# Non-zero starting count for three TensorE progress semaphores, with the waits of all engines shifted to match

A Trainium2 kernel in raw Bass, reviewed for correctness before it was run.

## The reference

~~~python
import jax, jax.numpy as jnp
from jax import lax
import numpy as np
D_MODEL = 1024
BATCH = 1
SEQ = 256
DEPTH = 2
HEAD_DIM = 64
ROPE_THETA = 10000.0
Q_BLOCK = 128
MLA_HEADS = 4
MLA_NOPE = 64
MLA_ROPE = 32
MLA_V = 64
MLA_Q_LORA = 256
MLA_KV_LORA = 128
MOBA_HEADS = 6
MOBA_BLOCK = 256
MOBA_TOPK = 3
MOBA_Q_CHUNK = 32
DIL_HEADS = 6
DIL_PAIRS = ((128, 1), (512, 4), (2048, 16))
MLA_W = MLA_HEADS * MLA_V
MOBA_W = MOBA_HEADS * HEAD_DIM
DIL_W = DIL_HEADS * HEAD_DIM
MIX_W = MLA_W + MOBA_W + DIL_W
SPLITS = (MLA_Q_LORA, MLA_KV_LORA, MLA_ROPE, 3 * MOBA_W, 3 * DIL_W)
N_IN = sum(SPLITS)
N_EXPERTS = 64
N_GROUPS = 8
EXP_PER_GROUP = N_EXPERTS // N_GROUPS
TOP_K = 2
D_EXPERT = 256
MOE_BLOCK = 128
ALPHA = (2 * DEPTH) ** 0.25
BETA = (8 * DEPTH) ** -0.25
LN_EPS = 1e-5
RMS_EPS = 1e-6
kernel_name = "hymba_mla_moba_dilated_grouped_moe"
def layer_norm(x, g, b):
    xf = x.astype(jnp.float32)
    mu = xf.mean(-1, keepdims=True)
    var = jnp.square(xf - mu).mean(-1, keepdims=True)
    return ((xf - mu) * lax.rsqrt(var + LN_EPS) * g + b).astype(x.dtype)
def rms_norm(x, g):
    xf = x.astype(jnp.float32)
    return (xf * lax.rsqrt(jnp.square(xf).mean(-1, keepdims=True) + RMS_EPS) * g).astype(x.dtype)
def rope_tables(n_pos, dim):
    inv = ROPE_THETA ** (-jnp.arange(0, dim, 2, dtype=jnp.float32) / dim)
    ang = jnp.arange(n_pos, dtype=jnp.float32)[:, None] * inv[None, :]
    return jnp.cos(ang), jnp.sin(ang)
def apply_rope(x, cos, sin):
    x1, x2 = jnp.split(x.astype(jnp.float32), 2, axis=-1)
    return jnp.concatenate([x1 * cos - x2 * sin, x2 * cos + x1 * sin], axis=-1).astype(x.dtype)
def causal_dense_attention(q, k, v):
    B, H, S, Dk = q.shape
    scale = Dk ** -0.5
    kpos = jnp.arange(S)
    def one_block(i):
        qb = lax.dynamic_slice_in_dim(q, i * Q_BLOCK, Q_BLOCK, axis=2)
        s = jnp.einsum('bhqd,bhkd->bhqk', qb, k, preferred_element_type=jnp.float32) * scale
        qpos = i * Q_BLOCK + jnp.arange(Q_BLOCK)
        s = jnp.where(kpos[None, :] <= qpos[:, None], s, -jnp.inf)
        p = jax.nn.softmax(s, axis=-1)
        return jnp.einsum('bhqk,bhkd->bhqd', p.astype(v.dtype), v)
    o = lax.map(one_block, jnp.arange(S // Q_BLOCK))
    return o.transpose(1, 2, 0, 3, 4).reshape(B, H, S, v.shape[-1])
def mla_attention(c_q, c_kv, k_r, q_norm, w_uq, kv_norm, w_ukv):
    B, S, _ = c_q.shape
    cos, sin = rope_tables(S, MLA_ROPE)
    q = (rms_norm(c_q, q_norm) @ w_uq).reshape(B, S, MLA_HEADS, MLA_NOPE + MLA_ROPE).transpose(0, 2, 1, 3)
    q = jnp.concatenate([q[..., :MLA_NOPE], apply_rope(q[..., MLA_NOPE:], cos, sin)], axis=-1)
    kv = (rms_norm(c_kv, kv_norm) @ w_ukv).reshape(B, S, MLA_HEADS, MLA_NOPE + MLA_V).transpose(0, 2, 1, 3)
    k_rope = apply_rope(k_r[:, None], cos, sin)
    k = jnp.concatenate([kv[..., :MLA_NOPE], jnp.broadcast_to(k_rope, (B, MLA_HEADS, S, MLA_ROPE))], axis=-1)
    v = kv[..., MLA_NOPE:]
    return causal_dense_attention(q, k, v)
def moba_attention(q, k, v):
    B, H, S, hd = q.shape
    n_kb = -(-S // MOBA_BLOCK)
    pad = ((0, 0), (0, 0), (0, n_kb * MOBA_BLOCK - S), (0, 0))
    kb = jnp.pad(k, pad).reshape(B, H, n_kb, MOBA_BLOCK, hd)
    vb = jnp.pad(v, pad).reshape(B, H, n_kb, MOBA_BLOCK, hd)
    k_mean = kb.astype(jnp.float32).mean(axis=3)
    gate = jnp.einsum('bhsd,bhnd->bhsn', q.astype(jnp.float32), k_mean)
    q_blk = jnp.arange(S) // MOBA_BLOCK
    gate = jnp.where(jnp.arange(n_kb)[None, :] < q_blk[:, None], gate, -jnp.inf)
    n_sel = min(MOBA_TOPK, n_kb)
    _, g_idx = lax.top_k(gate, n_sel)
    slot_ok = jnp.arange(n_sel)[None, :] < q_blk[:, None]
    bi = jnp.arange(B)[:, None, None, None]
    hi = jnp.arange(H)[None, :, None, None]
    scale = hd ** -0.5
    n_sk = n_sel * MOBA_BLOCK
    def one_chunk(c):
        s0 = c * MOBA_Q_CHUNK
        qc = lax.dynamic_slice_in_dim(q, s0, MOBA_Q_CHUNK, axis=2)
        idx = lax.dynamic_slice_in_dim(g_idx, s0, MOBA_Q_CHUNK, axis=2)
        ok = lax.dynamic_slice_in_dim(slot_ok, s0, MOBA_Q_CHUNK, axis=0)
        ks = kb[bi, hi, idx]
        vs = vb[bi, hi, idx]
        s_sel = jnp.einsum('bhqd,bhqnkd->bhqnk', qc, ks, preferred_element_type=jnp.float32) * scale
        s_sel = jnp.where(ok[None, None, :, :, None], s_sel, -jnp.inf).reshape(B, H, MOBA_Q_CHUNK, n_sk)
        own = s0 // MOBA_BLOCK
        k_own = lax.dynamic_slice_in_dim(kb, own, 1, axis=2)[:, :, 0]
        v_own = lax.dynamic_slice_in_dim(vb, own, 1, axis=2)[:, :, 0]
        s_own = jnp.einsum('bhqd,bhkd->bhqk', qc, k_own, preferred_element_type=jnp.float32) * scale
        qpos = s0 + jnp.arange(MOBA_Q_CHUNK)
        kpos = own * MOBA_BLOCK + jnp.arange(MOBA_BLOCK)
        s_own = jnp.where(kpos[None, :] <= qpos[:, None], s_own, -jnp.inf)
        p = jax.nn.softmax(jnp.concatenate([s_sel, s_own], axis=-1), axis=-1).astype(v.dtype)
        p_sel = p[..., :n_sk].reshape(B, H, MOBA_Q_CHUNK, n_sel, MOBA_BLOCK)
        return (jnp.einsum('bhqnk,bhqnkd->bhqd', p_sel, vs)
                + jnp.einsum('bhqk,bhkd->bhqd', p[..., n_sk:], v_own))
    o = lax.map(one_chunk, jnp.arange(S // MOBA_Q_CHUNK))
    return o.transpose(1, 2, 0, 3, 4).reshape(B, H, S, hd)
def dilated_attention(q, k, v):
    B, H, S, hd = q.shape
    scale = hd ** -0.5
    outs, lses = [], []
    for window, dil in DIL_PAIRS:
        W = window // dil
        unit = dil * W
        S_pad = -(-S // unit) * unit
        L = S_pad // dil
        nb = L // W
        def to_sub(t):
            t = jnp.pad(t, ((0, 0), (0, 0), (0, S_pad - S), (0, 0)))
            return t.reshape(B, H, L, dil, hd).transpose(0, 1, 3, 2, 4)
        def band(t):
            tp = jnp.pad(to_sub(t), ((0, 0), (0, 0), (0, 0), (W, 0), (0, 0))).reshape(B, H, dil, nb + 1, W, hd)
            return jnp.concatenate([tp[:, :, :, :-1], tp[:, :, :, 1:]], axis=4)
        qb = to_sub(q).reshape(B, H, dil, nb, W, hd)
        kw, vw = band(k), band(v)
        s = jnp.einsum('bhrnqd,bhrnkd->bhrnqk', qb, kw, preferred_element_type=jnp.float32) * scale
        ki = jnp.arange(2 * W) - W
        delta = jnp.arange(W)[:, None] - ki[None, :]
        key_abs = jnp.arange(nb)[:, None, None] * W + ki[None, None, :]
        valid = ((delta >= 0) & (delta <= W))[None] & (key_abs >= 0)
        s = jnp.where(valid[None, None, None], s, -jnp.inf)
        m = s.max(axis=-1, keepdims=True)
        e = jnp.exp(s - m)
        l = e.sum(axis=-1, keepdims=True)
        o = jnp.einsum('bhrnqk,bhrnkd->bhrnqd', e, vw.astype(jnp.float32)) / l
        lse = m + jnp.log(l)
        def back(t):
            return t.reshape(B, H, dil, L, t.shape[-1]).transpose(0, 1, 3, 2, 4).reshape(B, H, S_pad, t.shape[-1])[:, :, :S]
        outs.append(back(o))
        lses.append(back(lse))
    w = jax.nn.softmax(jnp.stack(lses, axis=0), axis=0)
    return (w * jnp.stack(outs, axis=0)).sum(axis=0).astype(q.dtype)
def hybrid_mixer(x, w_in, q_norm, w_uq, kv_norm, w_ukv, w_out):
    B, S, _ = x.shape
    h = x @ w_in
    offs = np.cumsum(SPLITS)[:-1].tolist()
    c_q, c_kv, k_r, qkv_b, qkv_c = jnp.split(h, offs, axis=-1)
    cos, sin = rope_tables(S, HEAD_DIM)
    def heads(t, n):
        return t.reshape(B, S, n, HEAD_DIM).transpose(0, 2, 1, 3)
    qb, kb, vb = [heads(t, MOBA_HEADS) for t in jnp.split(qkv_b, 3, axis=-1)]
    qc, kc, vc = [heads(t, DIL_HEADS) for t in jnp.split(qkv_c, 3, axis=-1)]
    o_a = mla_attention(c_q, c_kv, k_r, q_norm, w_uq, kv_norm, w_ukv)
    o_b = moba_attention(apply_rope(qb, cos, sin), apply_rope(kb, cos, sin), vb)
    o_c = dilated_attention(apply_rope(qc, cos, sin), apply_rope(kc, cos, sin), vc)
    o = jnp.concatenate([o_a, o_b, o_c], axis=1).transpose(0, 2, 1, 3).reshape(B, S, MIX_W)
    return o @ w_out
def route(xf, router_w, router_b):
    T = xf.shape[0]
    s = jax.nn.sigmoid((xf @ router_w).astype(jnp.float32))
    sb = (s + router_b.astype(jnp.float32)).reshape(T, N_GROUPS, EXP_PER_GROUP)
    g_sel = jnp.argmax(lax.top_k(sb, 2)[0].sum(-1), axis=-1)
    in_grp = sb[jnp.arange(T), g_sel]
    _, j = lax.top_k(in_grp, TOP_K)
    e_idx = g_sel[:, None] * EXP_PER_GROUP + j
    s_sel = jnp.take_along_axis(s, e_idx, axis=1)
    return e_idx, s_sel / s_sel.sum(-1, keepdims=True)
def moe_ffn(x, router_w, router_b, w1, w3, w2):
    B, S, D = x.shape
    T = B * S
    xf = x.reshape(T, D)
    e_idx, gates = route(xf, router_w, router_b)
    A = T * TOP_K
    e_flat = e_idx.reshape(A)
    t_flat = jnp.repeat(jnp.arange(T), TOP_K)
    order = jnp.argsort(e_flat)
    e_s, t_s, g_s = e_flat[order], t_flat[order], gates.reshape(A)[order]
    counts = jnp.bincount(e_flat, length=N_EXPERTS)
    start = jnp.cumsum(counts) - counts
    padded = (counts + MOE_BLOCK - 1) // MOE_BLOCK * MOE_BLOCK
    pend = jnp.cumsum(padded)
    dest = (pend - padded)[e_s] + (jnp.arange(A) - start[e_s])
    n_rows = A + N_EXPERTS * MOE_BLOCK
    n_blk = n_rows // MOE_BLOCK
    row_tok = jnp.full((n_rows,), T, jnp.int32).at[dest].set(t_s.astype(jnp.int32))
    row_gate = jnp.zeros((n_rows,), x.dtype).at[dest].set(g_s.astype(x.dtype))
    blk_exp = jnp.minimum(jnp.searchsorted(pend, jnp.arange(n_blk) * MOE_BLOCK, side='right'), N_EXPERTS - 1)
    x_pad = jnp.concatenate([xf, jnp.zeros((1, D), x.dtype)], axis=0)
    def one_block(args):
        toks, e = args
        xb = x_pad[toks]
        hb = jax.nn.silu(xb @ w1[e]) * (xb @ w3[e])
        return hb @ w2[e]
    y_rows = lax.map(one_block, (row_tok.reshape(n_blk, MOE_BLOCK), blk_exp)).reshape(n_rows, D)
    y = jax.ops.segment_sum(y_rows * row_gate[:, None], row_tok, num_segments=T + 1)[:T]
    return y.reshape(B, S, D)
def setup_inputs(seed: int = 0) -> dict:
    key = jax.random.key(seed)
    ks = jax.random.split(key, 17)
    def nrm(k, shape, scale):
        return jax.random.normal(k, shape, jnp.float32) * scale
    x = nrm(ks[0], (BATCH, SEQ, D_MODEL), 1.0)
    col = jnp.concatenate([
        jnp.ones((MLA_Q_LORA + MLA_KV_LORA + MLA_ROPE + 2 * MOBA_W,), jnp.float32),
        jnp.full((MOBA_W,), BETA, jnp.float32),
        jnp.ones((2 * DIL_W,), jnp.float32),
        jnp.full((DIL_W,), BETA, jnp.float32)])
    w_in = nrm(ks[1], (DEPTH, D_MODEL, N_IN), D_MODEL ** -0.5) * col
    mla_q_norm = 1.0 + nrm(ks[2], (DEPTH, MLA_Q_LORA), 0.02)
    mla_w_uq = nrm(ks[3], (DEPTH, MLA_Q_LORA, MLA_HEADS * (MLA_NOPE + MLA_ROPE)), MLA_Q_LORA ** -0.5)
    mla_kv_norm = 1.0 + nrm(ks[4], (DEPTH, MLA_KV_LORA), 0.02)
    kv_col = jnp.tile(jnp.concatenate([jnp.ones((MLA_NOPE,), jnp.float32), jnp.full((MLA_V,), BETA, jnp.float32)]), MLA_HEADS)
    mla_w_ukv = nrm(ks[5], (DEPTH, MLA_KV_LORA, MLA_HEADS * (MLA_NOPE + MLA_V)), MLA_KV_LORA ** -0.5) * kv_col
    w_out = nrm(ks[6], (DEPTH, MIX_W, D_MODEL), MIX_W ** -0.5 * BETA)
    ln1_g = 1.0 + nrm(ks[7], (DEPTH, D_MODEL), 0.02)
    ln1_b = nrm(ks[8], (DEPTH, D_MODEL), 0.02)
    router_w = nrm(ks[9], (D_MODEL, N_EXPERTS), D_MODEL ** -0.5)
    router_b = nrm(ks[10], (N_EXPERTS,), 0.01)
    moe_w1 = nrm(ks[11], (DEPTH, N_EXPERTS, D_MODEL, D_EXPERT), D_MODEL ** -0.5)
    moe_w3 = nrm(ks[12], (DEPTH, N_EXPERTS, D_MODEL, D_EXPERT), D_MODEL ** -0.5)
    moe_w2 = nrm(ks[13], (DEPTH, N_EXPERTS, D_EXPERT, D_MODEL), D_EXPERT ** -0.5 * BETA)
    ln2_g = 1.0 + nrm(ks[14], (DEPTH, D_MODEL), 0.02)
    ln2_b = nrm(ks[15], (DEPTH, D_MODEL), 0.02)
    return {"x": x, "w_in": w_in, "mla_q_norm": mla_q_norm, "mla_w_uq": mla_w_uq,
            "mla_kv_norm": mla_kv_norm, "mla_w_ukv": mla_w_ukv, "w_out": w_out,
            "ln1_g": ln1_g, "ln1_b": ln1_b, "router_w": router_w, "router_b": router_b,
            "moe_w1": moe_w1, "moe_w3": moe_w3, "moe_w2": moe_w2,
            "ln2_g": ln2_g, "ln2_b": ln2_b}
def reference(x, w_in, mla_q_norm, mla_w_uq, mla_kv_norm, mla_w_ukv, w_out, ln1_g, ln1_b,
              router_w, router_b, moe_w1, moe_w3, moe_w2, ln2_g, ln2_b):
    for l in range(DEPTH):
        mix = hybrid_mixer(x, w_in[l], mla_q_norm[l], mla_w_uq[l], mla_kv_norm[l], mla_w_ukv[l], w_out[l])
        x = layer_norm(ALPHA * x + mix, ln1_g[l], ln1_b[l])
        ffn = moe_ffn(x, router_w, router_b, moe_w1[l], moe_w3[l], moe_w2[l])
        x = layer_norm(ALPHA * x + ffn, ln2_g[l], ln2_b[l])
    return x
_drawn_inputs = setup_inputs
def setup_inputs(seed=0):
    import zlib
    import numpy as np
    out = dict(_drawn_inputs(seed))
    spreads = {}
    factors = {'mla_q_norm': 8.0, 'mla_kv_norm': 8.0}
    for name, (base, spread) in spreads.items():
        noise = np.random.default_rng([zlib.crc32(name.encode()), seed]).standard_normal(out[name].shape)
        drawn = base * np.exp(spread * noise) if base else spread * noise
        out[name] = __import__('jax').numpy.asarray(drawn.astype(out[name].dtype))
    for name, factor in factors.items():
        out[name] = (out[name] * factor).astype(out[name].dtype)
    return out
~~~

## The kernel before

This version passed the check below.

Parts that the change does not touch are left out, as marked.

~~~python
import numpy as np
DEPTH, SEQ, DM = 2, 256, 1024
P = 128
NT = SEQ // P
ROPE_THETA = 10000.0
MLA_HEADS, NOPE, ROPE, VDIM = 4, 64, 32, 64
Q_LORA, KV_LORA = 256, 128
HEADS, HD = 6, 64
GW = HEADS * HD
N_IN = Q_LORA + KV_LORA + ROPE + 6 * GW
QK = NOPE + ROPE
DC = DM // P
NE, NG, EPG, FE = 64, 8, 8, 256
BLK = 32
NB = P // BLK
BATCHES = NE // NB
MAX_ROUNDS = SEQ // BLK
ALPHA = (2 * DEPTH) ** 0.25
LN_EPS, RMS_EPS = 1e-5, 1e-6
NEG = -1e30
SK = P + SEQ
C0 = Q_LORA + KV_LORA + ROPE
IN_COLS = [(0, C0)] + [(C0 + i * GW, GW) for i in range(6)]
OUT_COLS = [(0, 352), (352, 352), (704, 320)]
DVE_STEPS = 106
DIL_PAIRS = ((128, 1), (512, 4), (2048, 16))
# ... lines 27 to 56 left out
def program(nc, a, consts, const_at, out):
# ... lines 58 to 61 left out
    ALU, ACT = mybir.AluOpType, mybir.ActivationFunctionType
    X = mybir.AxisListType.X
# ... lines 64 to 71 left out
    with ctx:
        def sb(name, cols, dt=F):
            return ctx.enter_context(nc.sbuf_tensor(name, [P, cols], dt))
        CT = sb("constants", consts.shape[1])
        router = sb("router", DC * NE)[:, :].rearrange("p (c e) -> p c e", c=DC)
        router_bias = sb("router_bias", NE)
        x = sb("x", NT * DM)[:, :].rearrange("p (t d) -> p t d", t=NT)
        w13 = sb("w13_ring", NB * 2 * DC * FE)[:, :].rearrange("p (k m c f) -> p k m c f", k=NB, m=2, c=DC)
        w2r = sb("w2_ring", NB * 2 * DM)[:, :].rearrange("p (k c d) -> p k c d", k=NB, c=2)
        stream = sb("stream", 2 * DC * C0)[:, :].rearrange("p (s n) -> p s n", s=2)
        xT_mem = sb("xT", DC * SEQ)
# ... lines 83 to 91 left out
            at[0] += n
            return v
        qaT = part(MLA_HEADS * SEQ).rearrange("p (h t) -> p h t", h=MLA_HEADS)
        kaT = part(MLA_HEADS * SEQ).rearrange("p (h t) -> p h t", h=MLA_HEADS)
        va = part(NT * MLA_HEADS * VDIM).rearrange("p (t h d) -> p t h d", t=NT, h=MLA_HEADS)
        kT = [part(3 * SEQ).rearrange("p (i t) -> p i t", i=3) for g in range(2)]
        vg = [part(NT * GW).rearrange("p (t n) -> p t n", t=NT) for g in range(2)]
        soft = at[0]
        scores = [part(SK) for i in range(2)]
        probs = [part(SK) for i in range(2)]
        probsT = [part(SK) for i in range(2)]
        at[0] = soft
        c0 = part(NT * C0).rearrange("p (t n) -> p t n", t=NT)
        w_uq = part(2 * MLA_HEADS * QK).rearrange("p (c n) -> p c n", c=2)
        w_ukv = part(MLA_HEADS * (NOPE + VDIM))
        at[0] = 0
        xg = part(DC * P).rearrange("p (c s) -> p c s", c=DC)
        partial = part(NB * 2 * FE).rearrange("p (k n) -> p k n", k=NB)
        chosen = part(NT * P).rearrange("p (t s) -> p t s", t=NT)
        gated = part(NT * P).rearrange("p (t s) -> p t s", t=NT)
        scatter = part(NT * P)
        eg, hn = part(FE), part(FE)
        hT = part(2 * P).rearrange("p (c s) -> p c s", c=2)
        y_rows = part(DM)
        ez, sg, sbias, v1, v2, key, sel1, sel2, gate, pos = [
            part(NT * NE).rearrange("p (t e) -> p t e", t=NT) for i in range(10)]
        top8 = part(NT * NG * 8).rearrange("p (t g k) -> p t g k", t=NT, g=NG)
        g2, gkey, gsel = [part(NT * NG).rearrange("p (t g) -> p t g", t=NT) for i in range(3)]
        assert at[0] <= 8192, at
        temps = sb("temps", 3456)
        qan = temps[:, 0:768].rearrange("p (t h d) -> p t h d", t=NT, h=MLA_HEADS)
        kan = temps[:, 768:1536].rearrange("p (t h d) -> p t h d", t=NT, h=MLA_HEADS)
        cqT = temps[:, 1536:2048].rearrange("p (c t) -> p c t", c=2)
        ckvT = temps[:, 2048:2304]
        roped = [temps[:, 2304 + GW * i:2304 + GW * (i + 1)] for i in range(2)]
        rot = temps[:, 3072:3456]
        ln_gb = temps[:, 0:2 * DM].rearrange("p (v d) -> p v d", v=2)
        def const(name, lo=0, hi=None):
            o, n = const_at[name]
            return CT[:, o + lo:o + (n if hi is None else hi)]
        ident = const("ident")
        ms, rstd = small[:, 0:8], small[:, 8:16]
        mean_var = small[:, 16:20].rearrange("p (t v) -> p t v", t=NT)
        stats = small[:, 20:56].rearrange("p (t i s) -> p t i s", t=NT, i=3)
        sumsq = small[:, 56:60]
        g_q, g_kv = small[:, 60:62], small[:, 62:63]
        red = small[:, 64:80]
        neg_max, row_sum, inv_sum = small[:, 80:112], small[:, 112:144], small[:, 144:176]
        kr = small[:, 176:240].rearrange("p (t d) -> p t d", t=NT)
        bank = [ctx.enter_context(nc.psum_tensor(f"bank{i}", [P, 512], F)) for i in range(8)]
        Y = [[bank[4 + 2 * t + n] for n in range(2)] for t in range(NT)]
        used = {}
        class Signal:
            def __init__(self, name, per_layer=0):
                self.sem, self.per_layer = ctx.enter_context(nc.semaphore(name)), per_layer
                used[name] = self
        consts_in = Signal("consts_in")
        passed = Signal("passed")
        x_loaded = Signal("x_loaded")
        stored = Signal("stored")
        slot_in = [Signal(f"stream_in{s}", 5 * 16) for s in range(2)]
        mla_w_in = Signal("mla_weights_in", 4 * 16)
        ln_in = Signal("ln_scales_in", 4 * 16)
        w13_in = [Signal(f"w13_in{k}") for k in range(NB)]
        w2_in = [Signal(f"w2_in{k}") for k in range(NB)]
        qz_zero = Signal("qz_zero")
        x_ready = Signal("x_ready", 2)
        xT_psum, xT_dve, xT_act = Signal("xT_psum", 8), Signal("xT_dve", 4), Signal("xT_act", 4)
        h_psum, h_act = Signal("h_psum", 14), Signal("h_act", 6)
        roped_ok = Signal("roped_ok", 8)
        ropT_psum, ropT_sb = Signal("ropT_psum", 8), Signal("ropT_sb", 8)
        pow_in, pow_out = Signal("pow_in", 3), Signal("pow_out", 3)
        c_norm, cT_psum, cT_sb = Signal("c_norm", 1), Signal("cT_psum", 1), Signal("cT_sb", 1)
        up_psum, up_act, up_dve = Signal("up_psum", 4), Signal("up_act", 4), Signal("up_dve", 2)
        upT_psum, upT_sb = Signal("upT_psum", 4), Signal("upT_sb", 4)
        s_psum, s_masked, e_done = Signal("s_psum", 16), Signal("s_masked", 16), Signal("e_done", 16)
        p_done, pT_psum, pT_sb = Signal("p_done", 16), Signal("pT_psum", 16), Signal("pT_sb", 16)
        o_psum, o_sb = Signal("o_psum", 16), Signal("o_sb", 8)
        mix_psum = Signal("mix_psum", 6)
        x1_ready = Signal("x1_ready", 2)
        z_psum, z_exp, picked, rank_psum, routed = (
            Signal("z_psum", 1), Signal("z_exp", 1), Signal("picked", 1), Signal("rank_psum", 1), Signal("routed", 1))
        y_done = Signal("y_done", 1)
        chosen_ok, gathered, xg_dve, xg_act = (
            Signal("chosen_ok"), Signal("gathered"), Signal("xg_dve"), Signal("xg_act"))
        part_psum, part_dve, part_act = Signal("part_psum"), Signal("part_dve"), Signal("part_act")
        gu_psum, eg_ok, hn_ok = Signal("gu_psum"), Signal("eg_ok"), Signal("hn_ok")
        gated_ok, scT_psum, scT_sb = Signal("gated_ok"), Signal("scT_psum"), Signal("scT_sb")
        hT_psum, hT_sb = Signal("hT_psum"), Signal("hT_sb")
        y2_psum, y2_dve, y2_act, y_added = (
            Signal("y2_psum"), Signal("y2_dve"), Signal("y2_act"), Signal("y_added"))
        dve_step, dve_batch_step = Signal("dve_step", DVE_STEPS), Signal("dve_batch_step")
        def after(eng, l, sig, n):
            eng.wait_ge(sig.sem, l * sig.per_layer + n)
        def plain(eng):
            eng.sem_inc(passed.sem, 1)
        def start_batches(eng, base, l):
            after(eng, l, routed, 1)
            plain(eng)
            n = eng.value_load(iters[0:1, 0:1], min_val=BATCHES, max_val=BATCHES * MAX_ROUNDS)
            return n, eng.snap(base, min_val=0, max_val=DEPTH * BATCHES * MAX_ROUNDS)
        block = ctx.enter_context(nc.Block())
        @block.sync
        def _(sp):
            sp.dma_start(x[:, :, :], x_in).then_inc(x_loaded.sem, 16)
            sp.dma_start(CT[:, :], consts).then_inc(consts_in.sem, 16)
            sp.dma_start(router, a["router_w"].rearrange("(p c) e -> p c e", c=DC)).then_inc(consts_in.sem, 16)
            sp.dma_start(router_bias[:, :], a["router_b"].partition_broadcast(P)).then_inc(consts_in.sem, 16)
            base = sp.alloc_register("sp_batches")
            sp.reg_mov(base, 0)
            with sp.Fori(0, DEPTH) as l:
                def stream_item(i):
                    if i < 2:
                        after(sp, l, mix_psum, 0)
                    elif i < 9:
                        after(sp, l, h_psum, 2 * (i - 1))
                    else:
                        after(sp, l, mix_psum, 2)
                    plain(sp)
                    w, (o, n) = (w_in, IN_COLS[i]) if i < 7 else (w_out, OUT_COLS[i - 7])
                    sp.dma_start(stream[:, i % 2, 0:DC * n].rearrange("p (c n) -> p c n", c=DC),
                                 w[l, :, :, o:o + n]).then_inc(slot_in[i % 2].sem, 16)
                def load_w13(e, k):
                    for m, w in enumerate((w1, w3)):
                        sp.dma_start(w13[:, k, m, :, :].rearrange("p c f -> p (c f)"),
                                     w[l * NE + e * NB + k]).then_inc(w13_in[k].sem, 16)
                def load_w2(e, k):
                    sp.dma_start(w2r[:, k, :, :].rearrange("p c d -> p (c d)"),
                                 w2[l * NE + e * NB + k]).then_inc(w2_in[k].sem, 16)
                b0 = sp.snap(base, min_val=0, max_val=DEPTH * BATCHES * MAX_ROUNDS)
                stream_item(0)
                stream_item(1)
                sp.wait_ge(part_psum.sem, b0 * NB)
                plain(sp)
                load_w13(0, 0)
                load_w13(0, 1)
                stream_item(2)
                load_w13(0, 2)
                stream_item(3)
                load_w13(0, 3)
                stream_item(4)
                sp.wait_ge(y2_psum.sem, b0)
                plain(sp)
                load_w2(0, 0)
                load_w2(0, 1)
                stream_item(5)
                load_w2(0, 2)
                load_w2(0, 3)
                for i in range(6, 10):
                    stream_item(i)
                n, b0 = start_batches(sp, base, l)
                with sp.Fori(1, n) as j:
                    e = j & (BATCHES - 1)
                    for k in range(NB):
                        sp.wait_ge(part_psum.sem, (b0 + j) * NB + (k + 1 - NB))
                        plain(sp)
                        load_w13(e, k)
                    sp.wait_ge(y2_psum.sem, b0 + j)
                    plain(sp)
                    for k in range(NB):
                        load_w2(e, k)
                sp.reg_add(base, base, n)
            sp.wait_ge(x_ready.sem, 2 * DEPTH + 2)
            sp.dma_start(x_out, x[:, :, :]).then_inc(stored.sem, 16)
            sp.wait_ge(stored.sem, 16)
        @block.gpsimd
        def _(pool):
            for g in range(2):
                nc.gpsimd.memset(qz[g][:, :, :, :], 0.0)
            nc.gpsimd.memset(small[:, 0:8], 1.0).then_inc(qz_zero.sem, 1)
            pool.wait_ge(consts_in.sem, 48)
            with pool.Fori(0, DEPTH) as l:
                for i, (lo, n) in enumerate(((0, 4), (4, 2), (6, 2))):
                    after(pool, l, pow_in, i + 1)
                    nc.gpsimd.tensor_tensor(rstd[:, lo:lo + n], ms[:, lo:lo + n], const("minus_half", 0, n),
                                            ALU.pow).then_inc(pow_out.sem, 1)
        @block.tensor
        def _(pe):
            base = pe.alloc_register("pe_batches")
            pe.reg_mov(base, 0)
            pe.wait_ge(consts_in.sem, 48)
            pe.wait_ge(qz_zero.sem, 1)
            mm = nc.tensor.matmul
            xc = x.rearrange("p t (d c) -> p t c d", c=DC)
            with pe.Fori(0, DEPTH) as l:
                def transpose_x(turn, ready):
                    for t in range(NT):
                        after(pe, l, ready, t + 1)
                        for g in range(2):
                            for c in range(4):
                                last = nc.tensor.transpose(bank[2 * t + g][:, c * P:(c + 1) * P],
                                                           xc[:, t, 4 * g + c, :], ident)
                            last.then_inc(xT_psum.sem, 1)
                    after(pe, l, xT_dve, 2 * turn + 2)
                    after(pe, l, xT_act, 2 * turn + 2)
                def project(b):
                    o, n = IN_COLS[b]
                    after(pe, l, slot_in[b % 2], 16 * (b // 2 + 1))
                    w = stream[:, b % 2, 0:DC * n].rearrange("p (c n) -> p c n", c=DC)
                    for t in range(NT):
                        if b - 2 in (0, 3):
                            after(pe, l, h_act, (b - 2) // 3 * 2 + t + 1)
                        elif b >= 2:
                            i = (b - 3) if b < 5 else (b - 4)
                            after(pe, l, roped_ok, 2 * i + t + 1)
                        for c in range(DC):
                            last = mm(bank[(2 * b + t) % 4][:, 0:n], xT[:, c, t * P:(t + 1) * P], w[:, c, :],
                                      start=c == 0, stop=c == DC - 1)
                        last.then_inc(h_psum.sem, 1)
                def turn_roped(i0):
                    for i in (i0, i0 + 1):
                        after(pe, l, roped_ok, i + 1)
                        if i >= 2:
                            after(pe, l, ropT_sb, i - 1)
                        for pair in range(3):
                            last = nc.tensor.transpose(bank[4 + i % 2][:, pair * P:(pair + 1) * P],
                                                       roped[i % 2][:, pair * P:(pair + 1) * P], ident)
                        last.then_inc(ropT_psum.sem, 1)
                transpose_x(0, x_ready)
                project(0)
                project(1)
                after(pe, l, c_norm, 1)
                for t in range(NT):
                    for c in range(2):
                        nc.tensor.transpose(bank[4][:, c * SEQ + t * P:c * SEQ + (t + 1) * P],
                                            c0[:, t, c * P:(c + 1) * P], ident)
                    last = nc.tensor.transpose(bank[5][:, t * P:(t + 1) * P],
                                               c0[:, t, Q_LORA:Q_LORA + KV_LORA], ident)
                last.then_inc(cT_psum.sem, 1)
                project(2)
# ... lines 322 to 391 left out
                for i, (o, w_) in enumerate(OUT_COLS):
# ... lines 393 to 395 left out
                    for t in range(NT):
                        for c in range(DC):
                            last = mm(bank[((6, 7), (0, 1), (2, 3))[i][t]][:, 0:w_], oT[:, c, t * P:(t + 1) * P],
                                      w[:, c, :], start=c == 0, stop=c == DC - 1)
                        last.then_inc(mix_psum.sem, 1)
                transpose_x(1, x1_ready)
                for t in range(NT):
# ... lines 403 to 418 left out
                def gather(b):
# ... lines 420 to 424 left out
                    last.then_inc(gathered.sem, 1)
                n, b0 = start_batches(pe, base, l)
                gather(b0 + l)
                with pe.Fori(0, n) as j:
                    b = b0 + j
                    g = b + l
                    pe.wait_ge(xg_dve.sem, g + 1)
                    pe.wait_ge(xg_act.sem, g + 1)
                    for k in range(NB):
                        pe.wait_ge(w13_in[k].sem, b * 32 + 32)
                        if k >= 2:
                            pe.wait_ge((part_dve if k % 2 == 0 else part_act).sem, b * 2 + 1)
                        for c in range(DC):
                            q = c % 4
                            last = mm(bank[k % 2][BLK * q:BLK * (q + 1), :], xg[:, c, BLK * k:BLK * (k + 1)],
                                      w13[:, k, :, c, :], start=c < 4, stop=c >= 4)
                        last.then_inc(part_psum.sem, 1)
                    gather(g + 1)
                    pe.wait_ge(part_dve.sem, b * 2 + 2)
                    pe.wait_ge(part_act.sem, b * 2 + 2)
                    pe.wait_ge(xg_dve.sem, g + 2)
                    for k in range(NB):
                        last = mm(bank[2][BLK * k:BLK * (k + 1), :], const("fold"), partial[:, k, :],
                                  start=True, stop=True)
# ... lines 449 to 460 left out
                    pe.wait_ge(hT_sb.sem, b + 1)
                    for k in range(NB):
                        pe.wait_ge(w2_in[k].sem, b * 16 + 16)
                    for h in range(2):
                        for c in range(2):
                            for k in range(NB):
                                last = mm(bank[2 + h][BLK * k:BLK * (k + 1), :], hT[:, c, BLK * k:BLK * (k + 1)],
                                          w2r[:, k, c, h * 512:(h + 1) * 512], start=c == 0, stop=c == 1)
                    last.then_inc(y2_psum.sem, 1)
                    pe.wait_ge(y2_dve.sem, b + 1)
                    pe.wait_ge(y2_act.sem, b + 1)
                    for t in range(NT):
                        for h in range(2):
                            last = mm(Y[t][h][:, :], scatter[:, t * P:(t + 1) * P], y_rows[:, h * 512:(h + 1) * 512],
                                      start=False, stop=True, skip_group_check=True)
                    last.then_inc(y_added.sem, 1)
                pe.reg_add(base, base, n)
        @block.vector
        def _(v):
# ... lines 480 to 487 left out
            with v.Fori(0, DEPTH) as l:
                steps = [0]
                def link(ins, hold=False):
# ... lines 491 to 493 left out
                    if hold:
                        plain(v)
                def signal(ins, sig, n):
                    ins.then_inc(sig.sem, 1)
                    after(v, l, sig, n)
                def copy_xT(turn):
                    for t in range(NT):
# ... lines 501 to 601 left out
                for i, (o, w_) in enumerate(OUT_COLS):
                    for t in range(NT):
                        after(v, l, mix_psum, 2 * i + t + 1)
                        link(stt(out=x[:, t, o:o + w_], in0=x[:, t, o:o + w_], scalar=float(ALPHA),
                                 in1=bank[((6, 7), (0, 1), (2, 3))[i][t]][:, 0:w_], op0=ALU.mult, op1=ALU.add))
# ... lines 607 to 633 left out
                    link(tt(key, src, over(red[:, c:c + 2], NE), ALU.is_equal))
                    link(tt(key, key, const("first64").unsqueeze(1).broadcast_to([P, NT, NE]), ALU.mult))
                    reduce(red[:, c + 2:c + 4], key)
                    link(tt(dst, key, over(red[:, c + 2:c + 4], NE), ALU.is_equal))
                first_greatest(sel1, v1, 4)
                link(stt(out=v2, in0=sel1, scalar=3 * NEG, in1=v1, op0=ALU.mult, op1=ALU.add))
                first_greatest(sel2, v2, 8)
                signal(tt(key, sel1, sel2, ALU.add), picked, 1)
                link(tt(gate, sg, key, ALU.mult))
                reduce(red[:, 12:14], gate, ALU.add)
                link(nc.vector.reciprocal(red[:, 14:16], red[:, 12:14]))
                link(tt(gate, gate, over(red[:, 14:16], NE), ALU.mult))
                after(v, l, rank_psum, 1)
                rank = bank[1][:, 0:2 * NE].rearrange("p (t e) -> p t e", t=NT)
                link(stt(out=pos, in0=rank, scalar=1.0, in1=key, op0=ALU.add, op1=ALU.mult))
                link(ts(pos, pos, -1.0, None, ALU.add))
                link(nc.vector.tensor_reduce(red[:, 0:1], bank[1][:, 2 * NE:3 * NE], X, ALU.max))
                link(ts(v1[:, 0, 0:MAX_ROUNDS - 1], const("thresholds"), red[:, 0:1], None, ALU.is_lt))
                link(nc.vector.tensor_reduce(red[:, 1:2], v1[:, 0, 0:MAX_ROUNDS - 1], X, ALU.add))
                signal(ts(iters[:, :], red[:, 1:2], float(BATCHES), float(BATCHES), ALU.mult, ALU.add), routed, 1)
                n, b0 = start_batches(v, base, l)
                def choose(e, b):
                    here = pos[:, :, bass.ds(e * NB, NB)].unsqueeze(3).broadcast_to([P, NT, NB, BLK])
                    slots = const("iota").unsqueeze(1).broadcast_to([P, NB, BLK])
                    for t in range(NT):
                        last = tt(chosen[:, t, :].rearrange("p (k s) -> p k s", k=NB), slots, here[:, t, :, :],
                                  ALU.is_equal)
                    last.then_inc(chosen_ok.sem, 1)
                    v.wait_ge(chosen_ok.sem, b + 1)
                def weigh(e, b):
                    g = gate[:, :, bass.ds(e * NB, NB)].unsqueeze(3).broadcast_to([P, NT, NB, BLK])
                    for t in range(NT):
                        tt(gated[:, t, :].rearrange("p (k s) -> p k s", k=NB),
                           chosen[:, t, :].rearrange("p (k s) -> p k s", k=NB), g[:, t, :, :], ALU.mult)
                    here = pos[:, :, bass.ds(e * NB, NB)]
                    ts(here, here, -float(BLK), None, ALU.add).then_inc(gated_ok.sem, 1)
                    v.wait_ge(gated_ok.sem, b + 1)
                def copy_gathered(g):
                    v.wait_ge(gathered.sem, g + 1)
                    nc.vector.tensor_copy(xg[:, 0:4, :], bank[2][:, :].rearrange("p (c s) -> p c s", c=4)
                                          ).then_inc(xg_dve.sem, 1)
                choose(0, b0 + l)
                weigh(0, b0 + l)
                copy_gathered(b0 + l)
                with v.Fori(0, n) as j:
                    b = b0 + j
                    g = b + l
                    e_next = (j + 1) & (BATCHES - 1)
                    v.wait_ge(gathered.sem, g + 1)
                    choose(e_next, g + 1)
                    for k in (0, 2):
                        v.wait_ge(part_psum.sem, b * NB + k + 1)
                        nc.vector.tensor_copy(partial[:, k, :], bank[k % 2][:, :]).then_inc(part_dve.sem, 1)
                    copy_gathered(g + 1)
                    v.wait_ge(eg_ok.sem, b + 1)
                    own = [0]
                    def blink(ins):
                        own[0] += 1
                        ins.then_inc(dve_batch_step.sem, 1)
                        v.wait_ge(dve_batch_step.sem, b * 3 + own[0])
                    blink(ts(eg, eg, 1.0, None, ALU.add))
                    blink(nc.vector.reciprocal(eg, eg))
                    blink(tt(eg, eg, bank[2][:, 0:FE], ALU.mult))
                    tt(hn, eg, bank[2][:, FE:2 * FE], ALU.mult).then_inc(hn_ok.sem, 1)
                    v.wait_ge(hT_psum.sem, b + 1)
                    nc.vector.tensor_copy(hT, bank[3][:, SEQ:2 * SEQ].rearrange("p (c s) -> p c s", c=2)
                                          ).then_inc(hT_sb.sem, 1)
                    v.wait_ge(scT_psum.sem, b + 1)
                    weigh(e_next, g + 1)
                    v.wait_ge(y2_psum.sem, b + 1)
                    nc.vector.tensor_copy(y_rows[:, 0:512], bank[2][:, :]).then_inc(y2_dve.sem, 1)
                v.reg_add(base, base, n)
                b1 = v.snap(base, min_val=0, max_val=DEPTH * BATCHES * MAX_ROUNDS)
                v.wait_ge(y_added.sem, b1)
                for t in range(NT):
                    for h in range(2):
                        last = nc.vector.bn_stats(stats[:, t, h, :], Y[t][h][:, :])
                link(last, hold=True)
                norm(1, lambda t, h: Y[t][h][:, :], x_ready, 2)
                assert steps[0] == DVE_STEPS, steps
        @block.scalar
        def _(act):
            base = act.alloc_register("act_batches")
            act.reg_mov(base, 0)
            fn = nc.scalar.activation
            act.wait_ge(consts_in.sem, 48)
            act.wait_ge(qz_zero.sem, 1)
            def copy(dst, src):
                return fn(dst, src, ACT.Copy)
            with act.Fori(0, DEPTH) as l:
                after(act, l, x_ready, 2)
                act.dma_start(w_uq, a["mla_w_uq"].rearrange("l (c p) n -> l p c n", p=P)[l]).then_inc(mla_w_in.sem, 16)
                act.dma_start(w_ukv, a["mla_w_ukv"][l]).then_inc(mla_w_in.sem, 16)
                act.dma_start(g_q, a["mla_q_norm"].rearrange("l (c p) -> l p c", p=P)[l],
                              allow_slow_non_contiguous=True).then_inc(mla_w_in.sem, 16)
                act.dma_start(g_kv, a["mla_kv_norm"].rearrange("l (c p) -> l p c", p=P)[l],
                              allow_slow_non_contiguous=True).then_inc(mla_w_in.sem, 16)
                def copy_xT(turn):
                    for t in range(NT):
                        after(act, l, xT_psum, 4 * turn + 2 * t + 2)
                        copy(xT[:, 4:8, t * P:(t + 1) * P], bank[2 * t + 1][:, :].rearrange("p (c t) -> p c t", c=4)
                             ).then_inc(xT_act.sem, 1)
                def take_roped(i0, dst_q=None, dst_k=None):
                    for t in range(NT):
                        i = i0 + t
                        after(act, l, ropT_psum, i + 1)
                        src = bank[4 + i % 2][:, 0:GW].rearrange("p (i t) -> p i t", i=3)
                        cols = slice(t * P, (t + 1) * P)
                        if dst_q is not None:
                            copy(dst_q[0:64, :, 0, cols], src[0:64, :, :])
                            copy(dst_q[64:128, :, 1, cols], src[64:128, :, :]).then_inc(ropT_sb.sem, 1)
                        else:
                            copy(dst_k[:, :, cols], src).then_inc(ropT_sb.sem, 1)
                def take_values(b, dst):
                    for t in range(NT):
                        after(act, l, h_psum, 2 * b + t + 1)
                        copy(dst[:, t, :], bank[(2 * b + t) % 4][:, 0:GW]).then_inc(h_act.sem, 1)
                copy_xT(0)
                for t in range(NT):
                    after(act, l, h_psum, t + 1)
                    copy(c0[:, t, :], bank[t][:, 0:C0]).then_inc(h_act.sem, 1)
# ... lines 755 to 767 left out
                    up = bank[6 + t][:, :].rearrange("p (h d) -> p h d", h=MLA_HEADS)
                    copy(kan[:, t, :, 0:NOPE], up[:, :, 0:NOPE])
                    copy(va[:, t, :, :], up[:, :, NOPE:NOPE + VDIM]).then_inc(up_act.sem, 1)
                take_roped(2, dst_k=kT[0])
                for i, dst in enumerate((qaT, kaT)):
                    for t in range(NT):
                        after(act, l, upT_psum, 2 * i + t + 1)
                        copy(dst[0:QK, :, t * P:(t + 1) * P],
                             bank[6 + t][0:QK, :].rearrange("p (h t) -> p h t", h=MLA_HEADS)).then_inc(upT_sb.sem, 1)
                take_roped(4, dst_q=qz[1])
                take_values(6, vg[1])
                take_roped(6, dst_k=kT[1])
                for j, name in enumerate(("ln1_g", "ln1_b")):
                    act.dma_start(ln_gb[:, j, :], a[name][l].partition_broadcast(P)).then_inc(ln_in.sem, 16)
                for n in range(20):
                    if n < 16:
                        after(act, l, s_masked, n + 1)
                        if n >= 2:
                            after(act, l, pT_psum, n - 1)
                        for t, (lo, hi) in enumerate(((0, P), (P, SK))):
                            c = 2 * n + t
                            total = {} if n >= MLA_HEADS + HEADS else {"accum_out": row_sum[:, c:c + 1]}
                            last = fn(probs[n % 2][:, lo:hi], scores[n % 2][:, lo:hi], ACT.Exp,
                                      bias=neg_max[:, c:c + 1], scale=-1.0, **total)
                        last.then_inc(e_done.sem, 1)
                    if 1 <= n <= 16:
                        m = n - 1
                        after(act, l, pT_psum, m + 1)
                        if m >= 2:
                            after(act, l, o_psum, m - 1)
                        copy(probsT[m % 2], bank[2 + m % 2][:, 0:SK]).then_inc(pT_sb.sem, 1)
                    if n >= 4 and n % 2 == 0:
                        i = (n - 4) // 2
                        after(act, l, o_psum, 2 * i + 2)
                        copy(oT[:, i, :], bank[4 + i % 2][:, 0:SEQ]).then_inc(o_sb.sem, 1)
                copy_xT(1)
                after(act, l, x1_ready, 2)
                for j, name in enumerate(("ln2_g", "ln2_b")):
                    act.dma_start(ln_gb[:, j, :], a[name][l].partition_broadcast(P)).then_inc(ln_in.sem, 16)
                after(act, l, z_psum, 1)
                fn(ez, bank[0][:, 0:NT * NE].rearrange("p (t e) -> p t e", t=NT), ACT.Exp, scale=-1.0
                   ).then_inc(z_exp.sem, 1)
                n, b0 = start_batches(act, base, l)
                def copy_gathered(g):
                    act.wait_ge(gathered.sem, g + 1)
                    copy(xg[:, 4:8, :], bank[3][:, :].rearrange("p (c s) -> p c s", c=4)).then_inc(xg_act.sem, 1)
                copy_gathered(b0 + l)
                with act.Fori(0, n) as j:
                    b = b0 + j
                    g = b + l
                    for k in (1, 3):
                        act.wait_ge(part_psum.sem, b * NB + k + 1)
                        copy(partial[:, k, :], bank[k % 2][:, :]).then_inc(part_act.sem, 1)
                    copy_gathered(g + 1)
                    act.wait_ge(gu_psum.sem, b + 1)
                    fn(eg, bank[2][:, 0:FE], ACT.Exp, scale=-1.0).then_inc(eg_ok.sem, 1)
                    act.wait_ge(scT_psum.sem, b + 1)
                    copy(scatter, bank[3][:, 0:SEQ]).then_inc(scT_sb.sem, 1)
                    act.wait_ge(y2_psum.sem, b + 1)
                    copy(y_rows[:, 512:1024], bank[3][:, :]).then_inc(y2_act.sem, 1)
                act.reg_add(base, base, n)
def kernel(**inputs):
    import concourse.bacc as bacc
    from concourse import mybir
    from concourse.bass_utils import run_bass_kernel_spmd
    nc = bacc.Bacc("TRN2", target_bir_lowering=False, num_devices=1)
    consts, const_at = shape_constants()
    arrays = {f"in_{k}": np.ascontiguousarray(v) for k, v in inputs.items()}
    arrays["in_constants"] = consts
    aps = {k[3:]: nc.dram_tensor(k, v.shape, mybir.dt.from_np(v.dtype), kind="ExternalInput").ap()
           for k, v in arrays.items()}
    shape = (1, SEQ, DM)
    out = nc.dram_tensor("out", shape, mybir.dt.float32, kind="ExternalOutput").ap()
    program(nc, aps, aps.pop("constants"), const_at, out)
    r = run_bass_kernel_spmd(nc, [arrays], core_ids=[0])
    return r.results[0]["out"]
~~~

## The change

The semaphores that tell the other engines how far TensorE has come with the output projection, the expert up-projections and the expert down-projections now start from one instead of zero. TensorE raises each of them once as its first act, and every wait on them adds the same offset through a new `start` field of `Signal`. Waits for "nothing has to be done yet" in the first layer thereby become waits for a real, positive count. The unused `used` dictionary is dropped.

~~~diff
--- before.py
+++ after.py
@@ -139,13 +139,12 @@
         neg_max, row_sum, inv_sum = small[:, 80:112], small[:, 112:144], small[:, 144:176]
         kr = small[:, 176:240].rearrange("p (t d) -> p t d", t=NT)
         bank = [ctx.enter_context(nc.psum_tensor(f"bank{i}", [P, 512], F)) for i in range(8)]
         Y = [[bank[4 + 2 * t + n] for n in range(2)] for t in range(NT)]
-        used = {}
         class Signal:
-            def __init__(self, name, per_layer=0):
+            def __init__(self, name, per_layer=0, start=0):
                 self.sem, self.per_layer = ctx.enter_context(nc.semaphore(name)), per_layer
-                used[name] = self
+                self.start = start
         consts_in = Signal("consts_in")
         passed = Signal("passed")
         x_loaded = Signal("x_loaded")
         stored = Signal("stored")
@@ -166,24 +165,24 @@
         upT_psum, upT_sb = Signal("upT_psum", 4), Signal("upT_sb", 4)
         s_psum, s_masked, e_done = Signal("s_psum", 16), Signal("s_masked", 16), Signal("e_done", 16)
         p_done, pT_psum, pT_sb = Signal("p_done", 16), Signal("pT_psum", 16), Signal("pT_sb", 16)
         o_psum, o_sb = Signal("o_psum", 16), Signal("o_sb", 8)
-        mix_psum = Signal("mix_psum", 6)
+        mix_psum = Signal("mix_psum", 6, start=1)
         x1_ready = Signal("x1_ready", 2)
         z_psum, z_exp, picked, rank_psum, routed = (
             Signal("z_psum", 1), Signal("z_exp", 1), Signal("picked", 1), Signal("rank_psum", 1), Signal("routed", 1))
         y_done = Signal("y_done", 1)
         chosen_ok, gathered, xg_dve, xg_act = (
             Signal("chosen_ok"), Signal("gathered"), Signal("xg_dve"), Signal("xg_act"))
-        part_psum, part_dve, part_act = Signal("part_psum"), Signal("part_dve"), Signal("part_act")
+        part_psum, part_dve, part_act = Signal("part_psum", start=1), Signal("part_dve"), Signal("part_act")
         gu_psum, eg_ok, hn_ok = Signal("gu_psum"), Signal("eg_ok"), Signal("hn_ok")
         gated_ok, scT_psum, scT_sb = Signal("gated_ok"), Signal("scT_psum"), Signal("scT_sb")
         hT_psum, hT_sb = Signal("hT_psum"), Signal("hT_sb")
         y2_psum, y2_dve, y2_act, y_added = (
-            Signal("y2_psum"), Signal("y2_dve"), Signal("y2_act"), Signal("y_added"))
+            Signal("y2_psum", start=1), Signal("y2_dve"), Signal("y2_act"), Signal("y_added"))
         dve_step, dve_batch_step = Signal("dve_step", DVE_STEPS), Signal("dve_batch_step")
         def after(eng, l, sig, n):
-            eng.wait_ge(sig.sem, l * sig.per_layer + n)
+            eng.wait_ge(sig.sem, l * sig.per_layer + (n + sig.start))
         def plain(eng):
             eng.sem_inc(passed.sem, 1)
         def start_batches(eng, base, l):
             after(eng, l, routed, 1)
@@ -220,18 +219,18 @@
                                  w2[l * NE + e * NB + k]).then_inc(w2_in[k].sem, 16)
                 b0 = sp.snap(base, min_val=0, max_val=DEPTH * BATCHES * MAX_ROUNDS)
                 stream_item(0)
                 stream_item(1)
-                sp.wait_ge(part_psum.sem, b0 * NB)
+                sp.wait_ge(part_psum.sem, b0 * NB + part_psum.start)
                 plain(sp)
                 load_w13(0, 0)
                 load_w13(0, 1)
                 stream_item(2)
                 load_w13(0, 2)
                 stream_item(3)
                 load_w13(0, 3)
                 stream_item(4)
-                sp.wait_ge(y2_psum.sem, b0)
+                sp.wait_ge(y2_psum.sem, b0 + y2_psum.start)
                 plain(sp)
                 load_w2(0, 0)
                 load_w2(0, 1)
                 stream_item(5)
@@ -242,12 +241,12 @@
                 n, b0 = start_batches(sp, base, l)
                 with sp.Fori(1, n) as j:
                     e = j & (BATCHES - 1)
                     for k in range(NB):
-                        sp.wait_ge(part_psum.sem, (b0 + j) * NB + (k + 1 - NB))
+                        sp.wait_ge(part_psum.sem, (b0 + j) * NB + (part_psum.start + k + 1 - NB))
                         plain(sp)
                         load_w13(e, k)
-                    sp.wait_ge(y2_psum.sem, b0 + j)
+                    sp.wait_ge(y2_psum.sem, b0 + j + y2_psum.start)
                     plain(sp)
                     for k in range(NB):
                         load_w2(e, k)
                 sp.reg_add(base, base, n)
@@ -266,8 +265,10 @@
                     nc.gpsimd.tensor_tensor(rstd[:, lo:lo + n], ms[:, lo:lo + n], const("minus_half", 0, n),
                                             ALU.pow).then_inc(pow_out.sem, 1)
         @block.tensor
         def _(pe):
+            for sig in (mix_psum, part_psum, y2_psum):
+                pe.sem_inc(sig.sem, sig.start)
             base = pe.alloc_register("pe_batches")
             pe.reg_mov(base, 0)
             pe.wait_ge(consts_in.sem, 48)
             pe.wait_ge(qz_zero.sem, 1)
@@ -681,9 +682,9 @@
                     e_next = (j + 1) & (BATCHES - 1)
                     v.wait_ge(gathered.sem, g + 1)
                     choose(e_next, g + 1)
                     for k in (0, 2):
-                        v.wait_ge(part_psum.sem, b * NB + k + 1)
+                        v.wait_ge(part_psum.sem, b * NB + (part_psum.start + k + 1))
                         nc.vector.tensor_copy(partial[:, k, :], bank[k % 2][:, :]).then_inc(part_dve.sem, 1)
                     copy_gathered(g + 1)
                     v.wait_ge(eg_ok.sem, b + 1)
                     own = [0]
@@ -699,9 +700,9 @@
                     nc.vector.tensor_copy(hT, bank[3][:, SEQ:2 * SEQ].rearrange("p (c s) -> p c s", c=2)
                                           ).then_inc(hT_sb.sem, 1)
                     v.wait_ge(scT_psum.sem, b + 1)
                     weigh(e_next, g + 1)
-                    v.wait_ge(y2_psum.sem, b + 1)
+                    v.wait_ge(y2_psum.sem, b + (y2_psum.start + 1))
                     nc.vector.tensor_copy(y_rows[:, 0:512], bank[2][:, :]).then_inc(y2_dve.sem, 1)
                 v.reg_add(base, base, n)
                 b1 = v.snap(base, min_val=0, max_val=DEPTH * BATCHES * MAX_ROUNDS)
                 v.wait_ge(y_added.sem, b1)
@@ -815,16 +816,16 @@
                 with act.Fori(0, n) as j:
                     b = b0 + j
                     g = b + l
                     for k in (1, 3):
-                        act.wait_ge(part_psum.sem, b * NB + k + 1)
+                        act.wait_ge(part_psum.sem, b * NB + (part_psum.start + k + 1))
                         copy(partial[:, k, :], bank[k % 2][:, :]).then_inc(part_act.sem, 1)
                     copy_gathered(g + 1)
                     act.wait_ge(gu_psum.sem, b + 1)
                     fn(eg, bank[2][:, 0:FE], ACT.Exp, scale=-1.0).then_inc(eg_ok.sem, 1)
                     act.wait_ge(scT_psum.sem, b + 1)
                     copy(scatter, bank[3][:, 0:SEQ]).then_inc(scT_sb.sem, 1)
-                    act.wait_ge(y2_psum.sem, b + 1)
+                    act.wait_ge(y2_psum.sem, b + (y2_psum.start + 1))
                     copy(y_rows[:, 512:1024], bank[3][:, :]).then_inc(y2_act.sem, 1)
                 act.reg_add(base, base, n)
 def kernel(**inputs):
     import concourse.bacc as bacc
~~~

## The check

The check is the build for the chip, then a run in the instruction-level simulator with its race detector on. The run must end, and the outputs must be finite and agree with the reference within bounds. The ways it can end:

A. it passes
B. a data race: two accesses to the same memory (SBUF, PSUM or DRAM) that nothing orders, a PSUM bank conflict among them
C. a semaphore race: a wait that different increments can meet, or an increment or clear that is not ordered with a wait and can change what the wait sees
D. deadlock or hang: instructions wait on each other for ever, whether the build finds the cycle, the simulator stops, or the run times out
E. NaN or inf turns up in an output or on the way
F. wrong values: finite, but they differ from the reference by more than the check allows
G. a read of memory that was never written or still holds another tile's data, or an access out of bounds
H. the build refuses the kernel: no space, an operand or instruction that the hardware rules do not allow, or a check of the builder such as low-precision accumulation
I. the chip stops the program with an error

## The review, before the run

The change moves the zero point of `mix_psum`, `part_psum` and `y2_psum`. Four things can go wrong: a wait left unshifted, a wait shifted twice, a cycle at startup, and an initial increment not ordered against the later ones.

**Startup.** SP's first wait in layer 0 is `after(sp, l, mix_psum, 0)`, which was >= 0 and is now >= 1. The increment comes from `pe.sem_inc(sig.sem, sig.start)`. That line stands before PE's `wait_ge(consts_in.sem, 48)` and before every other PE wait, so it depends on nothing. The loads that feed `consts_in` are issued by SP before its layer loop. No cycle.

**Order of increments.** All increments of the three semaphores come from PE. The Trainium skill's PSUM page warns that a sequencer increment placed after a matmul may fire before that matmul completes. Here the sequencer increment comes first in the stream and the matmul increments fire on completion later, so the first count is always the initial one. No second engine increments these semaphores.

**`mix_psum`, 6 per layer.** Every visible wait goes through `after`, which now adds `sig.start`.
- SP items 0 and 1 in layer 1 wait for 6 + 0 + 1 = 7, which is the initial count plus all six of layer 0.
- Item 9 waits for 6l + 3, after both matmul groups of output chunk 0, the last readers of that stream slot.
- DVE waits for 6l + 2i + t + 2, matching chunk i, tile t.

**`part_psum`, 4 per batch.** After batch b, slot k, the count is 1 + 4b + k + 1.
- DVE and ACT wait for `b * NB + (part_psum.start + k + 1)`, the same number.
- SP refills slot k for batch b when batch b-1 slot k is done: 1 + 4(b-1) + k + 1 = 4b + k - 2. The code's `(b0 + j) * NB + (part_psum.start + k + 1 - NB)` gives that. For b = 1, k = 0 it is 2.
- The layer head waits for `b0 * NB + part_psum.start`, all earlier batches.

**`y2_psum`, 1 per batch.** After batch b the count is b + 2.
- DVE and ACT wait for `b + (y2_psum.start + 1)`.
- SP waits for `b0 + j + y2_psum.start` before the next w2 load, meaning batch b-1 is done. The layer head uses `b0 + y2_psum.start`.

**Other signals.** `start` defaults to 0, so `after` gives the old threshold for all of them. `start_batches` waits on `routed`, which is unaffected. No visible raw wait on the three semaphores is missed, and none that uses `after` also adds the offset by hand.

**Buffers and PSUM.** No data instruction, address, bank or order within an engine changes. Each shifted wait is released by the same matmul as before. The new edges in the first layer only add order. The w13, w2 and stream rings therefore keep their protection, and banks 0 to 3 keep their handshakes.

**Build.** `sem_inc` is already used on PE by `plain` in `start_batches`. The thresholds are register expressions of the same kind with one more constant, and the largest grows by only one. SP needs an extra add in a few waits, which is a slight register cost. `used` has no reader in the code shown, and `self.start` is set for every `Signal`.

**Numerics and uninitialised reads.** Unchanged from the version that passed.

The place that deserves the least trust is the mix, on one semaphore, of a bare sequencer increment and increments attached to matmuls. A race detector that treats PE's sequencer and array as separate sources might object. Program order puts the bare one first, which should close it. A smaller doubt is an untouched, unseen line that waits on one of the three directly. The left-out PE, DVE and ACT stretches cover attention, routing and transposes, where such a wait has no purpose.

Chances: A 90%, B 2%, C 4%, D 1.5%, E 0.3%, F 0.5%, G 0.2%, H 1.2%, I 0.3%.

Forecast: A.

## The result

The version passed the check.

## Which parts matter

Each of these was run through the same check:

- the change without its part at lines 224 to 233 (from `sp.wait_ge(part_psum.sem, b0 * NB)`) of the kernel before: passed the check
- the change without its part at lines 246 to 270 (from `sp.wait_ge(part_psum.sem, (b0 + j) * NB + (k + 1 - NB))`) of the kernel before: deadlocked ("DeadlockException: Deadlock detected! / simulate(): machine quiescent with 44 timeline(s) still parked — deadlock: /   core 0 I-1123: parked on SemWait { wait: SyncWait { sync_type: semaphore, id: 122, ant_name: Some("h_act"), wait_mode: sem_ge_reg, wait_value: None, wait_reg: Some("DVE_tmp_1120") }, receive_overhead_ns: 7 }")
- the change without its part at lines 685 to 703 (from `v.wait_ge(part_psum.sem, b * NB + k + 1)`) of the kernel before: failed with a data race ("PsumBankConflict: PSUM bank conflict (core 0): DVE READ(bank0) and the earlier PE WRITE(bank0) both use PSUM bank 0, partitions 0-31, and nothing orders them: the earlier instruction is PE instruction #398 and engine DVE is only synchronized with PE instructions through #397. Two engines may not access one 2048-byte PSUM bank within the same 32-partition quadrant at the same time, reads included and whether or not their bytes overlap (here partitions 0-31 on PE and 0-127 on DVE): the bank is one single-ported RAM per partition and the hardware does not a")

## Why

Three semaphores move their zero point by one, so a wait keeps its old meaning only if it moves by the same one, and the extra count must arrive first.

**The initial count.** `pe.sem_inc(sig.sem, sig.start)` is PE's first act. It stands ahead of `pe.wait_ge(consts_in.sem, 48)`, so nothing can hold it back. SP's first wait inside the layer loop, at `stream_item(0)`, is now `mix_psum` >= 0 + 0 + 1 and is met by that increment alone.

The run without lines 246 to 270 drops this loop, together with the offset in SP's waits of the batch loop, and it deadlocks. In code order, SP waits for `mix_psum` in `stream_item(0)` before it issues the first `w_in` load. PE's `project(0)` waits on `slot_in`, which only SP's stream loads raise, all of them behind that wait. PE's `mix_psum` increments come after `project(0)` in its program. So SP waits for PE's later matmuls, and PE waits for SP's load. The parked wait in the message is DVE's on `h_act`. ACT raises `h_act` after `h_psum`, which follows `project`, so that wait is downstream of the cycle.

This run removed two things at once. The first stall is already explained by the missing increments, so it says nothing about the dropped SP offsets.

**The DVE waits.** After batch b, slot k, `part_psum` holds 1 + 4b + k + 1. DVE waits for `b * NB + (part_psum.start + k + 1)`, the same value. Without the offset, b = 0 and k = 0 would wait for 1, which the initial increment already satisfies. For k = 2 the threshold 4b + 3 is reached when slot 1 finishes. Either way `bank[k % 2]`, here bank 0, is read while PE may be writing it.

The run without lines 685 to 703 reports exactly that pair: DVE READ(bank0) against PE WRITE(bank0), with DVE synchronized one PE instruction short. The message does not say which k it was. The offset of the `y2_psum` wait in the same part was also dropped, and the run stopped before it could speak for that wait.

**SP's layer head.** The run without lines 224 to 233 passes, so the offset there is not needed for safety in this schedule. In layer 1 the unshifted `b0 * NB` is met when slot 2 of the last batch is done, so slots 0 and 1 are free. Slots 2 and 3 are loaded after `stream_item(2)` and `stream_item(3)`. Those wait for `h_psum` counts of layer 1, which PE produces only after all of layer 0's batches.

The unshifted `y2_psum` wait for `b0` would be one batch early. It follows `stream_item(4)`, however, which waits for three finished projections of layer 1. The offset keeps the numbers consistent. For w2 and for w13 slots 2 and 3 `h_psum` already supplies the order; slots 0 and 1 still rest on the `part_psum` wait, which is enough for them even unshifted.

**SP's refills in the batch loop.** Slot k for batch b needs 4b + k - 2, and the code waits for `(b0 + j) * NB + (part_psum.start + k + 1 - NB)`, the same value. Leaving out only this offset, with the increments kept, would release the load one slot early and let it overwrite weights that PE may still be reading (not run).

**`mix_psum`.** Its visible waits all use `after`, which adds `sig.start` in one place. Layer 1's first stream loads wait for 7, the initial count plus six. SP has by then passed `routed` of layer 0, which DVE raises after its own waits for all six tiles, so that order does not rest on the offset. Item 9's does: at 6l + 2 instead of 6l + 3, chunk 0's second tile could still be reading stream slot 1 when item 9 overwrites it (not run).

**Not settled.** ACT's waits, the `after` edit and the PE increments were not left out singly. ACT's rest on the same arithmetic as DVE's.

## On a chip

No run on a chip is shown. The code relies on the three semaphores being zero when PE adds its first count, and nothing printed clears them, so a repeated launch rests on a reset that is not shown. By the Trainium skill's PSUM page, an early read of bank 0 such as the one in the third run, where it overlaps PE's write in time, ends with an error status and mostly wrong data, not a stall; near the edge of the overlap the data can be wrong without the error.

## The review in hindsight

The forecast was right. The steps that decided it were the value "1 + 4b + k + 1" set beside the batch-loop waits on `part_psum`, and the note that the `sem_inc` stands before every PE wait. The run without the increments deadlocked and the run with DVE's waits unshifted raced, so both steps carry weight.

There is one real gap. At the layer head the review says only that the wait covers "all earlier batches" and treats it like the others. It did not see that `stream_item(2)` to `stream_item(4)`, through `h_psum`, already order the loads of w2 and of w13 slots 2 and 3, and that the unshifted `part_psum` wait still covers slots 0 and 1, so that this offset could be absent without harm. The review also did not work out what one unshifted wait would do; with b = 0 and k = 0 the threshold 1 is met at once, which shows where the danger lay.

The doubt about mixing a sequencer increment with matmul increments on one semaphore came to nothing: the detector accepted it.

## What to carry to other kernels

When a semaphore's starting count changes, list every wait on it, including those that bypass the helper, and compare each threshold with the count after the event it needs. A missed offset can let a consumer through one event early, and a missing initial increment can stop the first waiter for good, as it did here. Put the initial increment ahead of every wait of its engine. Before calling an offset essential, look for another wait that already gives the same order, as `h_psum` does at the layer head here for w2 and w13 slots 2 and 3, and check each buffer by itself: slots 0 and 1 still need the `part_psum` wait.
